# A change to a kernel

A Trainium2 kernel in Tile. Each change is traced through the code before it is run; then its result is given, and at the end why.

## The inputs

From the reference program:

~~~python
D_MODEL = 2048
BATCH = 1
SEQ = 256
DEPTH = 1
CONV_WIDTH = D_MODEL
CONV_K = 3
HEAD_DIM = 128
DILATED_PATTERNS = ((128, 1), (512, 4), (2048, 16))
N_GROUPS = 3
HEADS_PER_GROUP = 8
N_HEADS = N_GROUPS * HEADS_PER_GROUP
ATTN_WIDTH = N_HEADS * HEAD_DIM
ATTN_OUT_WIDTH = HEADS_PER_GROUP * HEAD_DIM
ROT_DIM = HEAD_DIM // 4
ROPE_THETA = 500000.0
BLOCK = 128
D_FF = 5632
FFN_CONV_K = 3
EPS = 1e-6
IN_COLS = 3 * CONV_WIDTH + 3 * ATTN_WIDTH + 2 * D_MODEL
kernel_name = "hybrid_shortconv_dilated_attn_convffn"
_drawn_inputs = setup_inputs
def setup_inputs(seed: int = 0) -> dict:
    key = jax.random.key(seed)
    ks = jax.random.split(key, 16)
    f32 = jnp.float32
    def normal(k, shape, fan_in):
        return jax.random.normal(k, shape, f32) * (fan_in ** -0.5)
    def gain(k, shape):
        return 1.0 + 0.01 * jax.random.normal(k, shape, f32)
    x = jax.random.normal(ks[0], (BATCH, SEQ, D_MODEL), f32)
    offset = jax.random.randint(ks[1], (BATCH, 1), 0, 1024, dtype=jnp.int32)
    positions = offset + jnp.arange(SEQ, dtype=jnp.int32)[None, :]
    return {
        "x": x,
        "positions": positions,
        "mix_norm": gain(ks[2], (DEPTH, D_MODEL)),
        "w_in": normal(ks[3], (DEPTH, D_MODEL, IN_COLS), D_MODEL),
        "conv_mix_w": normal(ks[4], (DEPTH, CONV_K, CONV_WIDTH), CONV_K),
        "w_conv_out": normal(ks[5], (DEPTH, CONV_WIDTH, D_MODEL), CONV_WIDTH),
        "q_norm": gain(ks[6], (DEPTH, HEAD_DIM)),
        "k_norm": gain(ks[7], (DEPTH, HEAD_DIM)),
        "w_attn_out": normal(ks[8], (DEPTH, ATTN_OUT_WIDTH, D_MODEL), ATTN_OUT_WIDTH),
        "w_merge_out": normal(ks[9], (DEPTH, D_MODEL, D_MODEL), D_MODEL),
        "ffn_norm": gain(ks[10], (DEPTH, D_MODEL)),
        "w_up": normal(ks[11], (DEPTH, D_MODEL, 2 * D_FF), D_MODEL),
        "ffn_conv_w": normal(ks[12], (DEPTH, FFN_CONV_K, 2 * D_FF), FFN_CONV_K),
        "w_down": normal(ks[13], (DEPTH, D_FF, D_MODEL), D_FF),
    }
def setup_inputs(seed=0):
    import zlib
    import numpy as np
    out = dict(_drawn_inputs(seed))
    spreads = {}
    factors = {'mix_norm': 5.826, 'q_norm': 8.0, 'k_norm': 8.0, 'ffn_norm': 8.0}
    for name, (base, spread) in spreads.items():
        noise = np.random.default_rng([zlib.crc32(name.encode()), seed]).standard_normal(out[name].shape)
        drawn = base * np.exp(spread * noise) if base else spread * noise
        out[name] = __import__('jax').numpy.asarray(drawn.astype(out[name].dtype))
    for name, factor in factors.items():
        out[name] = (out[name] * factor).astype(out[name].dtype)
    return out
~~~

## The kernel

This version passes the check below.

~~~python
import math
from contextlib import ExitStack
import numpy as np
import concourse.bass as bass
import concourse.tile as tile
from concourse import mybir
from concourse.masks import make_identity
from concourse._compat import with_exitstack
F32 = mybir.dt.float32
F32R = mybir.dt.float32r
I32 = mybir.dt.int32
AF = mybir.ActivationFunctionType
ALU = mybir.AluOpType
AX = mybir.AxisListType
P = 128
D = 2048
S = 256
NT = S // P
KT = D // P
HD = 128
SLOTS = 8
GROUPS = 3
DILATIONS = (1, 4, 16)
SPAN = 128
ATTN_W = GROUPS * SLOTS * HD
FF = 5632
CW = 512
FW = 256
NF = FW // P
ROT = 32
HALF_ROT = 16
THETA = 500000.0
EPS = 1e-6
SCALE = HD ** -0.5
NEG = -3.0e38
COL_CB, COL_CC, COL_CX = 0, D, 2 * D
COL_Q = 3 * D
COL_K = COL_Q + ATTN_W
COL_V = COL_K + ATTN_W
COL_GC = COL_V + ATTN_W
COL_GA = COL_GC + D
K4_BUFS = 24
K2_BUFS = 18
RAW_BUFS = 6
WARM = 7
SPLIT_BUFS = 3
LOAD_AHEAD = 8
SPLIT_AHEAD = 2
def _round_bits(v, bits):
    m, e = math.frexp(v)
    return math.ldexp(round(m * 2 ** bits), e - bits)
@with_exitstack
def hybrid_block(ctx: ExitStack, tc: tile.TileContext, x, positions, mix_norm, w_in, conv_mix_w,
                 w_conv_out, q_norm, k_norm, w_attn_out, w_merge_out, ffn_norm, w_up, ffn_conv_w,
                 w_down, out):
    nc = tc.nc
    PS = bass.MemoryType.PSUM
    cpool = ctx.enter_context(tc.tile_pool(name="consts", bufs=1))
    wpool = ctx.enter_context(tc.tile_pool(name="weights", bufs=1))
    kpool = ctx.enter_context(tc.tile_pool(name="work", bufs=K4_BUFS))
    spool = ctx.enter_context(tc.tile_pool(name="small", bufs=2))
    ps_mm = ctx.enter_context(tc.tile_pool(name="ps_mm", bufs=2, space=PS))
    ps_sc = ctx.enter_context(tc.tile_pool(name="ps_sc", bufs=1, space=PS))
    ps_one = ctx.enter_context(tc.tile_pool(name="ps_one", bufs=2, space=PS))
    def k4(name, dtype=F32):
        return kpool.tile([P, 4 * S], dtype, tag="k4", name=name)
    def k2(name, dtype=F32):
        return kpool.tile([P, 2 * S], dtype, tag="k2", name=name, bufs=K2_BUFS)
    def bank(name):
        return ps_one.tile([P, 512], F32, tag="one", name=name)
    chunks = []
    raws, splits = {}, {}
    issued = {"load": 0, "split": 0}
    def load_to(n):
        while issued["load"] < min(n, len(chunks)):
            i = issued["load"]
            w, r0, kc, c0, cw = chunks[i]
            raws[i] = wpool.tile([P, kc, cw], F32, tag="raw", name="raw", bufs=RAW_BUFS)
            nc.sync.dma_start(raws[i], w[r0:r0 + kc * P, c0:c0 + cw].rearrange("(k p) n -> p k n", p=P))
            issued["load"] += 1
    def split_to(n):
        while issued["split"] < min(n, len(chunks)):
            i = issued["split"]
            load_to(i + 1)
            raw = raws.pop(i)
            hi = wpool.tile(list(raw.shape), F32R, tag="whi", name="whi", bufs=SPLIT_BUFS)
            lo = wpool.tile(list(raw.shape), F32R, tag="wlo", name="wlo", bufs=SPLIT_BUFS)
            last["act"] = nc.scalar.activation(hi, raw, AF.Copy)
            last["dve"] = nc.vector.tensor_tensor(lo, raw, hi.bitcast(F32), op=ALU.subtract)
            splits[i] = (hi, lo)
            issued["split"] += 1
    last = {}
    side = []
    def after(n, fn):
        cur["n"] += 1
        side.append((cur["chunk"] + n, cur["n"], fn))
    cur = {"chunk": 0, "n": 0}
    def pump():
        while True:
            due = sorted(t for t in side if t[0] <= cur["chunk"])
            if not due:
                return
            side.remove(due[0])
            due[0][2]()
    def behind(fn):
        def run():
            with tc.issue_after(last["act"].ins), tc.issue_after(last["dve"].ins):
                fn()
        return run
    def flush_side():
        while side:
            t = min(side)
            side.remove(t)
            t[2]()
    blocks, steps = [], []
    def block(w, c0, r0, kts, mode, src, evac, name, kc=None):
        full, cw = (4, FW) if mode == "F" else (2, CW)
        kc = kc or full
        b = {"kts": kts, "mode": mode, "src": src, "evac": evac, "name": name}
        blocks.append(b)
        for k in range(0, kts, kc):
            steps.append((b, k, kc))
            chunks.append((w, r0 + k * P, kc, c0, cw))
    def interleave(n):
        half = n // 2
        for seq in (steps, chunks):
            head = seq[:n]
            seq[:n] = [head[i // 2 + (i % 2) * half] for i in range(n)]
    def run_blocks():
        for i, (b, k, kc) in enumerate(steps):
            kts, src = b["kts"], b["src"]
            if k == 0:
                b["ps"] = ps_mm.tile([P, 2, 512], F32, tag="mm", name="ps_" + b["name"])
            ps = b["ps"]
            cur["chunk"] = i
            pump()
            load_to(i + LOAD_AHEAD)
            split_to(i + SPLIT_AHEAD)
            hi, lo = splits.pop(i)
            end = k + kc >= kts
            order = [(j, m) for j in range(kc) for m in range(2)]
            if end and b is blocks[-1]:
                order.sort(key=lambda jm: jm[1])
            for j, m in order:
                kt = k + j
                xs = src(kt)
                first, last = kt == 0, kt == kts - 1
                if b["mode"] == "F":
                    w_ = slice(m * P, (m + 1) * P)
                    nc.tensor.matmul(ps[:, m, :], hi[:, j, w_], xs, start=first, stop=False)
                    nc.tensor.matmul(ps[:, m, :S], lo[:, j, w_], xs[:, :S], start=False, stop=last)
                else:
                    sh, sl = xs[:, m * P:(m + 1) * P], xs[:, S + m * P:S + (m + 1) * P]
                    nc.tensor.matmul(ps[:, m, :], sh, hi[:, j, :], start=first, stop=False)
                    nc.tensor.matmul(ps[:, m, :], sh, lo[:, j, :], start=False, stop=False)
                    nc.tensor.matmul(ps[:, m, :], sl, hi[:, j, :], start=False, stop=last)
            if end:
                b["evac"](ps)
    ident = cpool.tile([P, P], F32, name="ident")
    make_identity(nc, ident)
    ones = cpool.tile([P, P], F32, name="ones")
    nc.vector.memset(ones, 1.0)
    warm = ps_sc.tile([P, 4, S], F32, tag="sc", name="warm")
    for i in range(WARM):
        nc.tensor.matmul(warm[:, 0, :P], ones, ones, start=True, stop=True)
    x_v = x.rearrange("b (t p) d -> p (b t) d", p=P)
    def load_x(t_, c, cw):
        v = t_.rearrange("p (t n) -> p t n", t=NT)
        nc.sync.dma_start(v, x_v[:, :, c * cw:(c + 1) * cw])
        return v
    prow = cpool.tile([P, P], F32, name="prow")
    nc.scalar.dma_start(prow[0:16, :], mix_norm.rearrange("l (c p) -> (l c) p", p=P))
    fcw = cpool.tile([88, 3, P], F32, name="fcw")
    gq = cpool.tile([P, HD], F32, name="gq")
    gk = cpool.tile([P, HD], F32, name="gk")
    pos = cpool.tile([P, NT], I32, name="pos")
    cols = cpool.tile([P, 80], F32, name="cols")
    fconv = cpool.tile([P, 3, 88], F32, name="fconv")
    def first_gains():
        tp = bank("tp")
        nc.tensor.transpose(tp[:, :16], prow[0:16, :], ident[0:16, 0:16])
        return nc.vector.tensor_copy(cols[:, 0:16], tp[:, :16])
    prow2 = cpool.tile([64, P], F32, name="prow2")
    def late_params():
        nc.gpsimd.dma_start(prow2[0:16, :], ffn_norm.rearrange("l (c p) -> (l c) p", p=P))
        nc.gpsimd.dma_start(prow2[16:64, :], conv_mix_w.rearrange("l k (c p) -> (l k c) p", p=P))
        nc.gpsimd.dma_start(fcw, ffn_conv_w.rearrange("l k (c p) -> c (l k) p", p=P))
        nc.gpsimd.dma_start(gq, q_norm.to_broadcast([P, HD]))
        nc.gpsimd.dma_start(gk, k_norm.to_broadcast([P, HD]))
        nc.gpsimd.dma_start(pos, positions.rearrange("b (t p) -> p (b t)", p=P))
    def late_cols():
        tq = bank("tp")
        for k in range(3):
            nc.tensor.transpose(tq[:, k * 88:(k + 1) * 88], fcw[:, k, :], ident[0:88, 0:88])
        nc.tensor.transpose(tq[:, 264:328], prow2, ident[0:64, 0:64])
        nc.vector.tensor_copy(fconv.rearrange("p k c -> p (k c)"), tq[:, :264])
        nc.vector.tensor_copy(cols[:, 16:80], tq[:, 264:328])
    def row_squares(xs, ssq, c):
        junk = k2("junk")
        n = xs.shape[2]
        for t in range(NT):
            nc.scalar.activation(junk[:, :n], xs[:, t, :], AF.Square, accum_out=ssq[:, t, c:c + 1])
    def parts(t_):
        return t_.rearrange("p (k h s) -> p k h s", k=2, h=2)
    def transposed(xs, i, gain0, store, name):
        store[i] = k4(name, F32R)
        pv = parts(store[i])
        tp_ = bank("tp")
        for k in range(2):
            for t in range(NT):
                nc.tensor.transpose(tp_[:, k * S + t * P:k * S + (t + 1) * P],
                                    xs[:, t, k * P:(k + 1) * P], ident)
        for k in range(2):
            g = cols[:, gain0 + 2 * i + k:gain0 + 2 * i + k + 1]
            src = tp_[:, k * S:(k + 1) * S]
            h = nc.scalar.activation(pv[:, k, 0, :], src, AF.Copy, scale=g)
            l = nc.vector.scalar_tensor_tensor(pv[:, k, 1, :], src, g, pv.bitcast(F32)[:, k, 0, :],
                                               op0=ALU.mult, op1=ALU.subtract)
        return h, l
    def rms_rows(ssq, name):
        r = cpool.tile([P, NT], F32, name=name)
        rb = cpool.tile([P, S], F32, name=name + "b")
        nc.vector.tensor_reduce(r, ssq, axis=AX.X, op=ALU.add)
        nc.vector.tensor_scalar(r, r, 1.0 / D, EPS, op0=ALU.mult, op1=ALU.add)
        nc.scalar.activation(r, r, AF.Sqrt)
        nc.vector.reciprocal(r, r)
        return r, rb
    def rms_bcast(r, rb):
        dg = spool.tile([P, NT, P], F32, tag="dg", name="dg", bufs=1)
        for t in range(NT):
            nc.vector.tensor_scalar(dg[:, t, :], ident, r[:, t:t + 1], None, op0=ALU.mult)
        tp_ = bank("tp")
        nc.tensor.matmul(tp_[:, :S], ones, dg.rearrange("p t q -> p (t q)"), start=True, stop=True)
        nc.vector.tensor_copy(rb, tp_[:, :S])
    def v2(t_):
        return t_.rearrange("p (f s) -> p f s", f=NF)
    def bc(rb):
        return rb[:, None, :].to_broadcast([P, NF, S])
    def fsum(ps, name):
        a, u = k2(name + "a"), k2(name)
        nc.scalar.activation(v2(a), ps[:, :, S:], AF.Copy)
        nc.vector.tensor_tensor(v2(u), ps[:, :, :S], v2(a), op=ALU.add)
        return u
    def split2(t_, name):
        p4 = k4(name, F32R)
        pv = parts(p4)
        nc.scalar.activation(pv[:, :, 0, :], v2(t_), AF.Copy)
        nc.vector.tensor_tensor(pv[:, :, 1, :], v2(t_), pv.bitcast(F32)[:, :, 0, :], op=ALU.subtract)
        return p4
    def dwconv(u, tap, name):
        y = k2(name)
        uv, yv = v2(u), v2(y)
        for f in range(NF):
            nc.scalar.activation(yv[:, f, :], uv[:, f, :], AF.Copy, scale=tap(2, f))
            nc.vector.scalar_tensor_tensor(yv[:, f, 1:], uv[:, f, :S - 1], tap(1, f), yv[:, f, 1:],
                                           op0=ALU.mult, op1=ALU.add)
            nc.vector.scalar_tensor_tensor(yv[:, f, 2:], uv[:, f, :S - 2], tap(0, f), yv[:, f, 2:],
                                           op0=ALU.mult, op1=ALU.add)
        return y
    def src_of(store, b0=0):
        def src(kt):
            c, k = divmod(kt, 2)
            return store[b0 + c][:, k * 512:(k + 1) * 512]
        return src
    X = [None] * 8
    x_src = src_of(X)
    cy, m1 = [None] * 8, [None] * 8
    keep = {}
    def ev_cc(nb):
        def evac(ps):
            u = fsum(ps, "cc")
            def scaled():
                nc.vector.tensor_tensor(v2(u), v2(u), bc(rb1), op=ALU.mult)
                keep["cc"] = u
            after(4, scaled) if nb == 0 else scaled()
        return evac
    def ev_cx(nb):
        def evac(ps):
            u = fsum(ps, "cx")
            def convolved():
                nc.vector.tensor_tensor(v2(u), v2(u), bc(rb1), op=ALU.mult)
                nc.vector.tensor_tensor(u, u, keep.pop("cc"), op=ALU.mult)
                c = 32 + 2 * nb
                keep["y"] = dwconv(u, lambda k, f: cols[:, c + k * 16 + f:c + k * 16 + f + 1], "cy")
            after(3, convolved) if nb == 0 else convolved()
        return evac
    def ev_cb(nb):
        def evac(ps):
            z = fsum(ps, "cb")
            nc.vector.tensor_tensor(v2(z), v2(z), bc(rb1), op=ALU.mult)
            nc.vector.tensor_tensor(z, z, keep.pop("y"), op=ALU.mult)
            cy[nb] = split2(z, "conv")
        return evac
    def ev_gate(store, nb):
        def evac(ps):
            g = fsum(ps, "gate")
            nc.vector.tensor_tensor(v2(g), v2(g), bc(rb1), op=ALU.mult)
            nc.scalar.activation(g, g, AF.Sigmoid)
            store[nb] = g
        return evac
    gconv, gattn = [None] * 8, [None] * 8
    def ev_conv_out(nb):
        def evac(ps):
            m1[nb] = fsum(ps, "m1")
            nc.vector.tensor_tensor(m1[nb], m1[nb], gconv[nb], op=ALU.mult)
        return evac
    rot = {}
    def rope_tables():
        n = NT * HALF_ROT
        inv = [float(np.float32(THETA ** (-i * (2.0 / ROT)))) for i in range(HALF_ROT)]
        def t(name):
            return spool.tile([P, n], F32, tag=name, name=name, bufs=1)
        posf = cpool.tile([P, NT], F32, name="posf")
        nc.vector.tensor_copy(posf, pos)
        freq = cpool.tile([P, HALF_ROT], F32, name="freq")
        for i in range(HALF_ROT):
            nc.vector.memset(freq[:, i:i + 1], inv[i])
        ang = t("ang")
        for q in range(NT):
            nc.vector.tensor_scalar(ang[:, q * HALF_ROT:(q + 1) * HALF_ROT], freq, posf[:, q:q + 1],
                                    None, op0=ALU.mult)
        MAGIC = 1.5 * 2.0 ** 23
        TWO_PI = 2.0 * math.pi
        def nearest(dst, src, unit):
            nc.vector.tensor_scalar(dst, src, MAGIC * unit, None, op0=ALU.add)
            nc.vector.tensor_scalar(dst, dst, -MAGIC * unit, None, op0=ALU.add)
        def axpy(dst, a, c, b):
            nc.vector.scalar_tensor_tensor(dst, a, c, b, op0=ALU.mult, op1=ALU.add)
        tmp, turns, part = t("tmp"), t("turns"), t("part")
        nc.vector.memset(turns, 0.0)
        for unit in (2.0 ** 20, 2.0 ** 9):
            nearest(part, ang, unit)
            axpy(ang, part, -1.0, ang)
            nc.vector.tensor_scalar(part, part, 1.0 / unit, None, op0=ALU.mult)
            frac = math.fmod(unit / TWO_PI, 1.0)
            frac -= round(frac)
            big = round(frac * 2.0 ** 12) / 2.0 ** 12
            t2 = t("t2")
            nc.vector.tensor_scalar(t2, part, big, None, op0=ALU.mult)
            nearest(tmp, t2, 1.0)
            axpy(t2, tmp, -1.0, t2)
            axpy(t2, part, frac - big, t2)
            nc.vector.tensor_tensor(turns, turns, t2, op=ALU.add)
        c1 = _round_bits(TWO_PI, 12)
        c2 = _round_bits(TWO_PI - c1, 12)
        c3 = TWO_PI - c1 - c2
        def wrap(a):
            nc.vector.tensor_scalar(tmp, a, 1.0 / TWO_PI, None, op0=ALU.mult)
            nearest(tmp, tmp, 1.0)
            for c in (c1, c2, c3):
                axpy(a, tmp, -c, a)
        wrap(ang)
        axpy(ang, turns, TWO_PI, ang)
        wrap(ang)
        nc.vector.tensor_scalar(ang, ang, 3.1415925, -3.1415925, op0=ALU.min, op1=ALU.max)
        sin, hs = t("sin"), t("hs")
        nc.scalar.activation(sin, ang, AF.Sin)
        nc.scalar.activation(hs, ang, AF.Sin, scale=0.5)
        cosd = cpool.tile([P, NT, 2, HALF_ROT], F32, name="cosd")
        sind = cpool.tile([P, NT, 2, HALF_ROT], F32, name="sind")
        nc.vector.tensor_tensor(hs, hs, hs, op=ALU.mult)
        sv, hv = (a.rearrange("p (t i) -> p t i", t=NT) for a in (sin, hs))
        for h in range(2):
            nc.vector.tensor_scalar(cosd[:, :, h, :], hv, -2.0, 1.0, op0=ALU.mult, op1=ALU.add)
            nc.vector.tensor_scalar(sind[:, :, h, :], sv, (-1.0, 1.0)[h], None, op0=ALU.mult)
        rot["cos"], rot["sin"] = cosd, sind
    masks = []
    def make_masks():
        for t in range(NT):
            n = (t + 1) * P
            m = cpool.tile([P, GROUPS, n], F32, name=f"mask{t}")
            d = spool.tile([P, n], I32, tag="maskd", name="maskd", bufs=1)
            nc.gpsimd.iota(d, pattern=[[-1, n]], base=t * P, channel_multiplier=1)
            for g, dil in enumerate(DILATIONS):
                if dil == 1:
                    nc.gpsimd.memset(m[:, g, :], 0.0)
                    nc.gpsimd.affine_select(m[:, g, :], m[:, g, :], pattern=[[1, n]], base=SPAN - t * P,
                                            channel_multiplier=-1, compare_op=ALU.is_ge, fill=NEG)
                else:
                    e = spool.tile([P, n], I32, tag="maske", name="maske", bufs=1)
                    nc.vector.tensor_scalar(e, d, dil - 1, None, op0=ALU.bitwise_and)
                    nc.vector.tensor_scalar(m[:, g, :], e, 0.0, NEG, op0=ALU.not_equal, op1=ALU.mult)
                nc.gpsimd.affine_select(m[:, g, :], m[:, g, :], pattern=[[-1, n]], base=t * P,
                                        channel_multiplier=1, compare_op=ALU.is_ge, fill=NEG)
            masks.append(m)
    qT, kT, vS = {}, {}, {}
    att = [None] * 4
    def ev_qk(store, gain, g, name):
        def evac(ps):
            qs = k4(name + "s").rearrange("p (t n) -> p t n", t=NT)
            for t in range(NT):
                nc.scalar.activation(qs[:, t, :], ps[:, t, :], AF.Copy, scale=r1[:, t:t + 1])
            store[g] = k4(name + "T").rearrange("p (h s) -> p h s", h=4)
            def normed(t):
                q = qs[:, t, :]
                sq = k2(name + "q")
                nc.scalar.activation(sq, q, AF.Square)
                rs = spool.tile([P, 4], F32, tag="rs", name="rs")
                nc.vector.tensor_reduce(rs, sq.rearrange("p (h d) -> p h d", d=HD), axis=AX.X, op=ALU.add)
                nc.vector.tensor_scalar(rs, rs, 1.0 / HD, EPS, op0=ALU.mult, op1=ALU.add)
                nc.scalar.activation(rs, rs, AF.Sqrt)
                nc.vector.reciprocal(rs, rs)
                qh = q.rearrange("p (h d) -> p h d", d=HD)
                nc.vector.tensor_tensor(qh, qh, rs[:, :, None].to_broadcast([P, 4, HD]), op=ALU.mult)
                nc.vector.tensor_tensor(qh, qh, gain[:, None, :].to_broadcast([P, 4, HD]), op=ALU.mult)
                sv = sq[:, :4 * ROT].rearrange("p (h d) -> p h d", d=ROT)
                av = sq[:, 256:256 + 4 * ROT].rearrange("p (h d) -> p h d", d=ROT)
                cb = rot["cos"][:, t].rearrange("p a i -> p (a i)")[:, None, :].to_broadcast([P, 4, ROT])
                for a, b in ((0, 1), (1, 0)):
                    sb = rot["sin"][:, t, a, :][:, None, :].to_broadcast([P, 4, HALF_ROT])
                    nc.vector.tensor_tensor(sv[:, :, a * HALF_ROT:(a + 1) * HALF_ROT],
                                            qh[:, :, b * HALF_ROT:(b + 1) * HALF_ROT], sb, op=ALU.mult)
                nc.vector.tensor_tensor(av, qh[:, :, :ROT], cb, op=ALU.mult)
                nc.vector.tensor_tensor(qh[:, :, :ROT], av, sv, op=ALU.add)
            def turned(t):
                tp_ = bank("tp")
                for h in range(4):
                    nc.tensor.transpose(tp_[:, h * P:(h + 1) * P], qs[:, t, h * HD:(h + 1) * HD], ident)
                nc.scalar.copy(store[g][:, :, t * P:(t + 1) * P], tp_.rearrange("p (h s) -> p h s", h=4))
            for t in range(NT):
                after(1 + t, lambda t=t: normed(t))
                after(5 + t, lambda t=t: turned(t))
        return evac
    def ev_v(g):
        def evac(ps):
            vS[g] = k4("v").rearrange("p (t n) -> p t n", t=NT)
            for t in range(NT):
                nc.scalar.activation(vS[g][:, t, :], ps[:, t, :], AF.Copy, scale=r1[:, t:t + 1])
        return evac
    def attend(half, s, t, ctxt):
        n = (t + 1) * P
        blocks_ = [(g, kb) for g in range(GROUPS) for kb in range(t + 1)]
        nb = len(blocks_)
        def scores():
            if s % 2 == 0 and t == 0:
                att[half * 2 + s // 2] = k4("att", F32R)
            sc = ps_sc.tile([P, 4, S], F32, tag="sc", name="sc")
            for g in range(GROUPS):
                nc.tensor.matmul(sc[:, g, :n], qT[g][:, s, t * P:(t + 1) * P], kT[g][:, s, :n],
                                 start=True, stop=True)
            sm = spool.tile([P, GROUPS, n], F32, tag=f"sm{t}", name="sm", bufs=1)
            mx = spool.tile([P, 4], F32, tag="mx", name="mx")
            nc.vector.tensor_tensor(sm, sc[:, :GROUPS, :n], masks[t], op=ALU.add)
            nc.vector.tensor_reduce(mx[:, 0:1], sm, axis=AX.XY, op=ALU.max)
            nc.vector.tensor_scalar(mx[:, 1:2], mx[:, 0:1], -SCALE, None, op0=ALU.mult)
            nc.scalar.activation(sm, sm, AF.Exp, bias=mx[:, 1:2], scale=SCALE, accum_out=mx[:, 2:3])
            nc.vector.reciprocal(mx[:, 3:4], mx[:, 2:3])
            nc.vector.tensor_scalar(sm, sm, mx[:, 3:4], None, op0=ALU.mult)
            ctxt["sm"] = sm
        def turned():
            sm = ctxt["sm"]
            pT = spool.tile([P, nb, P], F32, tag=f"pT{t}", name="pT", bufs=1)
            for b0 in range(0, nb, 3):
                tp_ = bank("tp")
                for i, (g, kb) in enumerate(blocks_[b0:b0 + 3]):
                    nc.tensor.transpose(tp_[:, i * P:(i + 1) * P], sm[:, g, kb * P:(kb + 1) * P], ident)
                eng = nc.vector.tensor_copy if b0 else nc.scalar.copy
                eng(pT[:, b0:b0 + 3, :].rearrange("p b q -> p (b q)"), tp_[:, :3 * P])
            ctxt["pT"] = pT
        def values():
            pT, pv = ctxt["pT"], bank("pv")
            for i, (g, kb) in enumerate(blocks_):
                nc.tensor.matmul(pv[:, :P], vS[g][:, kb, s * HD:(s + 1) * HD], pT[:, i, :],
                                 start=i == 0, stop=i == nb - 1)
            av = parts(att[half * 2 + s // 2])
            o = slice(t * P, (t + 1) * P)
            nc.scalar.activation(av[:, s % 2, 0, o], pv[:, :P], AF.Copy)
            nc.vector.tensor_tensor(av[:, s % 2, 1, o], pv[:, :P], av.bitcast(F32)[:, s % 2, 0, o],
                                    op=ALU.subtract)
        return scores, turned, values
    def ev_attention(half, evac0):
        def evac(ps):
            evac0(ps)
            n = KT // 2 - 2
            for s in range(4):
                for t in range(NT):
                    for d, fn in zip((0, 3, 6), attend(half, s, t, {})):
                        after(n + d, fn)
                    n += 1 + t
        return evac
    mg = [None] * 8
    def ev_attn_out(nb):
        def evac(ps):
            z = fsum(ps, "mz")
            nc.vector.tensor_tensor(z, z, gattn[nb], op=ALU.mult)
            nc.vector.tensor_tensor(z, z, m1[nb], op=ALU.add)
            mg[nb] = split2(z, "mg")
        return evac
    x2, H2 = [None] * 4, [None] * 8
    ssq2 = cpool.tile([P, NT, 4], F32, name="ssq2")
    norm2 = {}
    def ev_merge(nb):
        def evac(ps):
            x2[nb] = load_x(k4("x2"), nb, CW)
            nc.vector.tensor_tensor(x2[nb], ps, x2[nb], op=ALU.add)
            for half in range(2):
                after(half, lambda half=half: transposed(x2[nb][:, :, half * 2 * P:(half + 1) * 2 * P],
                                                         2 * nb + half, 16, H2, "h2"))
            row_squares(x2[nb], ssq2, nb)
            if nb == 3:
                norm2["r"], norm2["rb"] = rms_rows(ssq2, "r2")
                after(3, lambda: rms_bcast(norm2["r"], norm2["rb"]))
        return evac
    act = {}
    def ev_up(b, is_val):
        def evac(ps):
            u = fsum(ps, "up")
            nc.vector.tensor_tensor(v2(u), v2(u), bc(norm2["rb"]), op=ALU.mult)
            c = b * 2 + (44 if is_val else 0)
            y = dwconv(u, lambda k, f: fconv[:, k, c + f:c + f + 1], "upc")
            if is_val:
                nc.vector.tensor_tensor(y, y, keep.pop("silu"), op=ALU.mult)
                act[b] = split2(y, "act")
            else:
                nc.scalar.activation(y, y, AF.Silu)
                keep["silu"] = y
        return evac
    out_v = out.rearrange("b (t p) d -> p (b t) d", p=P)
    def ev_down(nb, last):
        def evac(ps):
            if not last:
                nc.vector.tensor_tensor(x2[nb], ps, x2[nb], op=ALU.add)
                return
            for t in range(NT):
                nc.vector.tensor_tensor(x2[nb][:, t], ps[:, t], x2[nb][:, t], op=ALU.add)
                nc.sync.dma_start(out_v[:, t, nb * CW:(nb + 1) * CW], x2[nb][:, t])
        return evac
    W_in, W_co, W_ao, W_mo, W_up, W_dn = (w[0] for w in (w_in, w_conv_out, w_attn_out, w_merge_out, w_up, w_down))
    for nb in range(8):
        block(W_in, COL_CC + nb * FW, 0, KT, "F", x_src, ev_cc(nb), "cc", 4 if nb else 2)
        block(W_in, COL_CX + nb * FW, 0, KT, "F", x_src, ev_cx(nb), "cx", 4 if nb else 2)
        block(W_in, COL_CB + nb * FW, 0, KT, "F", x_src, ev_cb(nb), "cb")
    cy_src = src_of(cy)
    for nb in range(8):
        block(W_in, COL_GC + nb * FW, 0, KT, "F", x_src, ev_gate(gconv, nb), "gc")
        block(W_co, nb * FW, 0, KT, "F", cy_src, ev_conv_out(nb), "co")
    for half in range(2):
        for g in range(GROUPS):
            c = (g * SLOTS + half * 4) * HD
            block(W_in, COL_Q + c, 0, KT, "T", x_src, ev_qk(qT, gq, g, "q"), "q")
            block(W_in, COL_K + c, 0, KT, "T", x_src, ev_qk(kT, gk, g, "k"), "k")
        for g in range(GROUPS):
            c = (g * SLOTS + half * 4) * HD
            ev = ev_v(g)
            if g == GROUPS - 2:
                ev = ev_attention(half, ev)
            block(W_in, COL_V + c, 0, KT, "T", x_src, ev, "v")
        for nb in range(4 * half, 4 * half + 4):
            block(W_in, COL_GA + nb * FW, 0, KT, "F", x_src, ev_gate(gattn, nb), "ga")
    at_src = src_of(att)
    for nb in range(8):
        block(W_ao, nb * FW, 0, SLOTS, "F", at_src, ev_attn_out(nb), "ao")
    m_src = src_of(mg)
    for nb in range(4):
        block(W_mo, nb * CW, 0, KT, "T", m_src, ev_merge(nb), "mo")
    h_src = src_of(H2)
    NB = FF // FW
    for b0, b1 in ((0, NB // 2), (NB // 2, NB)):
        for b in range(b0, b1):
            block(W_up, b * FW, 0, KT, "F", h_src, ev_up(b, False), "ug")
            block(W_up, FF + b * FW, 0, KT, "F", h_src, ev_up(b, True), "uv")
        a_src = src_of(act, b0)
        for nb in range(4):
            block(W_dn, nb * CW, b0 * FW, 2 * (b1 - b0), "T", a_src, ev_down(nb, b1 == NB), "dn")
    interleave(2 * KT // 2)
    ssq1 = cpool.tile([P, NT, 8], F32, name="ssq1")
    xt = []
    for i in range(8):
        xt.append(load_x(k2("x"), i, FW))
        if i < 3:
            load_to(2 * i + 2)
    r1 = rb1 = None
    def rms_first():
        nonlocal r1, rb1
        r1, rb1 = rms_rows(ssq1, "r1")
    with tc.issue_after(first_gains().ins):
        split_to(1)
    h0, l0 = transposed(xt[0], 0, 0, X, "xT")
    with tc.issue_after(h0.ins), tc.issue_after(l0.ins):
        split_to(2)
    for i in range(8):
        if i:
            after(2 * i - 1, lambda i=i: transposed(xt[i], i, 0, X, "xT"))
        after(2 * i + 2, behind(lambda i=i: row_squares(xt[i], ssq1, i)))
    after(6, behind(late_params))
    after(16, rms_first)
    after(18, lambda: rms_bcast(r1, rb1))
    after(18, late_cols)
    after(40, behind(rope_tables))
    after(50, behind(make_masks))
    run_blocks()
    flush_side()
_INS = ["x", "positions", "mix_norm", "w_in", "conv_mix_w", "w_conv_out", "q_norm", "k_norm",
        "w_attn_out", "w_merge_out", "ffn_norm", "w_up", "ffn_conv_w", "w_down"]
def kernel(**inputs):
    import concourse.bacc as _bacc
    from concourse.bass_utils import run_bass_kernel_spmd as _run
    nc = _bacc.Bacc("TRN2", target_bir_lowering=False, num_devices=1)
    arrays, args = {}, []
    for name in _INS:
        a = np.ascontiguousarray(inputs[name])
        arrays[f"in_{name}"] = a
        args.append(nc.dram_tensor(f"in_{name}", a.shape, mybir.dt.from_np(a.dtype), kind="ExternalInput").ap())
    o = nc.dram_tensor("out_0", (1, S, D), F32, kind="ExternalOutput").ap()
    with tile.TileContext(nc) as tc:
        hybrid_block(tc, *args, o)
    r = _run(nc, [arrays], core_ids=[0])
    return r.results[0]["out_0"]
~~~

## The check

Each version is built for the chip and then run in the instruction-level simulator with its race detector on. The run must end, and the outputs must be finite and agree with the reference within bounds. A version can fail by a data race, a semaphore race, a deadlock, NaN or inf, wrong values, a read of memory that it has not written, or a refusal by the build. The simulator fills memory that was never written with NaN and refuses most reads of bytes that still belong to an earlier tile. Tile gives a tile its slot at its first write; tiles of one tag take their slots in the order in which the code first writes them, while other ready work may be reordered; a deadlock over slots is found when the kernel is built. The race detector takes semaphore waits and drains, with what follows from them, as order. Queue order serves between TensorE's matmuls and transposes, except in the row-tile case below; on another engine it does not order a compute instruction's write after an earlier compute instruction's read, whatever the distance. It also counts as data races, when nothing orders them, two engines on one PSUM bank and 32-partition quadrant, reads included; two matmuls from different row tiles of one tiling mode into one bank and quadrant; and two Pool instructions in which different Q7 cores both read or both write the same 16 partitions, the cores being counted from each operand's start partition. A wait on an engine's compute instruction covers its earlier compute instructions. Most reads of SBUF or PSUM bytes last written under another tensor's name are refused, padding included.

## Change 1, to the kernel above

~~~diff
--- before.py
+++ after.py
@@ -126,6 +126,7 @@
         for seq in (steps, chunks):
             head = seq[:n]
             seq[:n] = [head[i // 2 + (i % 2) * half] for i in range(n)]
+            seq[n - 3], seq[n - 2] = seq[n - 2], seq[n - 3]
     def run_blocks():
         for i, (b, k, kc) in enumerate(steps):
             kts, src = b["kts"], b["src"]
@@ -168,9 +169,11 @@
         v = t_.rearrange("p (t n) -> p t n", t=NT)
         nc.sync.dma_start(v, x_v[:, :, c * cw:(c + 1) * cw])
         return v
-    prow = cpool.tile([P, P], F32, name="prow")
+    prow, fcw_t = k2("prow"), k2("fcw")
+    prow2 = prow[0:64, 2 * P:3 * P]
+    prow = prow[:, :P]
     nc.scalar.dma_start(prow[0:16, :], mix_norm.rearrange("l (c p) -> (l c) p", p=P))
-    fcw = cpool.tile([88, 3, P], F32, name="fcw")
+    fcw = fcw_t[0:88, :3 * P].rearrange("c (k p) -> c k p", k=3)
     gq = cpool.tile([P, HD], F32, name="gq")
     gk = cpool.tile([P, HD], F32, name="gk")
     pos = cpool.tile([P, NT], I32, name="pos")
@@ -180,7 +183,6 @@
         tp = bank("tp")
         nc.tensor.transpose(tp[:, :16], prow[0:16, :], ident[0:16, 0:16])
         return nc.vector.tensor_copy(cols[:, 0:16], tp[:, :16])
-    prow2 = cpool.tile([64, P], F32, name="prow2")
     def late_params():
         nc.gpsimd.dma_start(prow2[0:16, :], ffn_norm.rearrange("l (c p) -> (l c) p", p=P))
         nc.gpsimd.dma_start(prow2[16:64, :], conv_mix_w.rearrange("l k (c p) -> (l k c) p", p=P))
@@ -580,7 +582,7 @@
         split_to(2)
     for i in range(8):
         if i:
-            after(2 * i - 1, lambda i=i: transposed(xt[i], i, 0, X, "xT"))
+            after(min(2 * i - 1, 12), lambda i=i: transposed(xt[i], i, 0, X, "xT"))
         after(2 * i + 2, behind(lambda i=i: row_squares(xt[i], ssq1, i)))
     after(6, behind(late_params))
     after(16, rms_first)
~~~

### Trace

1. The diff, hunk by hunk.
 - `interleave` swaps entries n-3 and n-2 of `steps` and `chunks`, after the interleaving of each.
 - `prow` and `fcw` move from the consts pool to tag "k2" (18 slots of [128, 512] fp32). `prow2` becomes columns 256 to 383 of partitions 0 to 63 of the prow tile, `prow` its first 128 columns, and `fcw` a [88, 3, 128] view.
 - The separate `prow2` tile goes.
 - The due chunk of `transposed(xt[i], ...)` becomes `min(2 * i - 1, 12)`.

2. The swap by numbers. `interleave(2 * KT // 2)` gives n = 16, half = 8. The first two blocks have kc = 2, so 8 steps each. After interleaving, even positions are cc0..cc7 and odd ones cx0..cx7: position 13 is cx6, 14 is cc7, 15 is cx7. The swap makes 13 = cc7 and 14 = cx6. Both lists get the same swap, so `splits.pop(i)` still pairs a step with its own weights. Within each block k still ascends, so `first` and `last` fall correctly.

3. Is X[7] present for cc7, now at step 13? It reads `src(14)` and `src(15)`, that is store[7]. With the clamp, `transposed` for i = 7 is due at 12, and i = 6 at 11. `pump()` runs before the matmuls of a step, so X[7] is written at chunk 12, before its first read. X[6] is written at 11 and read from step 12. Closed by `min(2 * i - 1, 12)`.

4. The parameter views. `prow[0:16, :128]` is written by the scalar DMA and read by the transpose in `first_gains`. `prow2` rows 0 to 15 and 16 to 63 are both written in `late_params` (chunk 6) before `late_cols` (chunk 18) transposes all 64 rows with `ident[0:64, 0:64]`. The fcw view covers 88 × 384 elements, all written by one DMA from a (c, 3, p) pattern; 384 fits in 512. No unwritten column of either tile is read.

5. Do the two extra k2 tiles starve the tag? The prow tile and eight x tiles take 9 slots at the start; fcw is first written at chunk 6. x tile i is finished after `row_squares` at chunk 2i + 2. Even with all eight x tiles held, prow and fcw make 10, a junk tile 11, and cc and cx add two each by step 15: 15 of 18. Old x tiles and junk tiles have readers that need no later k2 tile, and `late_cols` releases prow and fcw without needing a k2 tile. No cycle of slots appears here.

6. What else hangs on the step number of cc7? Its end now calls `b["evac"](ps)` with `cur["chunk"]` = 13, where it was 14. For nb = 0, `ev_cc` runs `after(4, scaled)`, so `scaled` is due at 17 in place of 18. cx still ends at step 15, so `after(3, convolved)` stays at 18.

7. `scaled` executes `nc.vector.tensor_tensor(v2(u), v2(u), bc(rb1), op=ALU.mult)`. Who has written rb1 by chunk 17? `after(16, rms_first)` runs `rms_rows`, which creates `rb = cpool.tile([P, S], F32, name=name + "b")` but writes only r. The one writer of rb is `nc.vector.tensor_copy(rb, tp_[:, :S])` in `rms_bcast`, queued by `after(18, lambda: rms_bcast(r1, rb1))`.

8. Does `pump` at 17 pull the broadcast forward? It takes only `t[0] <= cur["chunk"]`; the 18 entries stay. Before the change, both were due at 18 and `rms_bcast` had the smaller sequence number, so it came first. Now the read of rb1 is emitted at chunk 17 and the write one pump later. Tile derives dependencies from the emitted order, so the write follows the read; nothing can put the broadcast ahead of it. rb1 is a name of its own in the consts pool, with no earlier contents.

9. Remaining places: `convolved` at 18 comes after `rms_bcast` by sequence number and finds `keep["cc"]` set at 17. cb begins at step 16, so only the two "mm" slots are open before then. Neither adds a fault.

10. Weighing: the parameter views, the clamp and the slots hold up. The rb1 read before its only write is certain on every schedule, since it is fixed in the emitted order. It should be met as a read of never-written memory, ahead of any NaN spreading from it; a refusal of such a tile at build is the lesser possibility. The forecast is a failure of kind G.

Verdict before the run: it reads memory that it has not written, or goes out of bounds (chance of passing: 3 in 100).

### Result

The version read memory that it had not written, or went out of bounds.

~~~text
RuntimeError: Attempt to read data for sbuf tensor r1b_484 (id: 103) accessed memory that's uninitialized
~~~

## Trying a fix

Steps 6 to 8 found this: `r1b_484` is the tile behind `rb1`, read by `scaled` at chunk 17 and first written at 18. The swap set it off. A repair must put `scaled` back at 18; raising its delay to 5 leaves every producer untouched.

~~~diff
--- before.py
+++ after.py
@@ -275,5 +275,5 @@
                 nc.vector.tensor_tensor(v2(u), v2(u), bc(rb1), op=ALU.mult)
                 keep["cc"] = u
-            after(4, scaled) if nb == 0 else scaled()
+            after(5, scaled) if nb == 0 else scaled()
         return evac
     def ev_cx(nb):
~~~

With 13 + 5 = 18, `scaled` runs in the pump that holds `rms_bcast`. The broadcast was queued before `run_blocks`, so it goes first; `scaled` was queued at 13 and precedes `convolved`, queued at 15, which pops `keep["cc"]`. The cc tile was already held past step 17, so the count of 15 k2 slots out of 18 does not grow. The remaining risk is a fault in the moved parameter views that the first one hid. Chance of passing: 92 in 100.

The patched version passed the check.

The run confirms that `scaled` at 18 reads a written tile, and that no second fault hid behind the first; the patched version was not run on a chip. The patch cures the fault and gives up only the one-chunk-earlier due time of `scaled`. "A repair must put `scaled` back at 18" is too strong: `after(17, lambda: rms_bcast(r1, rb1))` would also put the write first, since `rms_first` is due at 16.

## Why change 1 failed

`pump` runs only entries with `t[0] <= cur["chunk"]`, by the code, and the simulator refuses most reads of bytes not yet written, this `tensor_tensor` read of `rb1` among them, by the check's rules and the message. Before the change, the equal due chunk and the smaller sequence number of `rms_bcast` protected these lines.

On a chip (not run), the code has `scaled` multiply cc by whatever bytes the tile held, so the result would be wrong there too.

The trace in hindsight. The forecast was right. Steps 6 to 8 decided it and hold. One sentence of step 5 is false: "Old x tiles and junk tiles have readers that need no later k2 tile". `row_squares` reads an x tile while it writes `junk`, a k2 tile that is first written later, so finishing an x tile does need a free slot. Step 5's own count of 15 of 18 leaves three, and the patched version met no deadlock. The first run settles that the early read is refused as uninitialized memory and not by the build, the lesser possibility that step 10 left open.

To carry over. When a change reorders steps whose position sets the due time of queued work, recompute the due chunk of each `after` call made at a moved block end, and compare it, tie-break included, with the due chunk of whatever writes the tile it reads and of whatever uses what it leaves.
